# A change to a kernel

A Trainium2 kernel in raw Bass. Each change is traced through the code before it is run; then its result is given, and at the end why.

## The inputs

From the reference program:

~~~python
D_MODEL = 1024
BATCH = 1
SEQ = 512
DEPTH = 1
GDN_HEADS = 4
GDN_HEAD_DIM = 128
GDN_WIDTH = GDN_HEADS * GDN_HEAD_DIM
CONV_WIDTH = 4
GDN_CHUNK = 64
DSA_HEADS = 4
DSA_HEAD_DIM = 128
DSA_WIDTH = DSA_HEADS * DSA_HEAD_DIM
Q_RANK = 256
KV_RANK = 256
IDX_HEADS = 16
IDX_DIM = 64
IDX_TOPK_MAX = 256
Q_BLOCK = 128
REL_BUCKETS = 32
REL_MAX_DIST = 1024
PEER_HEADS = 8
PEER_KEYS = 128
PEER_EXPERTS = PEER_KEYS * PEER_KEYS
PEER_KEY_DIM = 256
PEER_TOPK = 16
PEER_BLOCK = 128
MIX_WIDTH = GDN_WIDTH + DSA_WIDTH
IN_SPLIT_SIZES = (GDN_WIDTH, GDN_WIDTH, GDN_WIDTH, GDN_WIDTH, GDN_HEADS, GDN_HEADS,
                  Q_RANK, KV_RANK, IDX_DIM, IDX_HEADS)
IN_WIDTH = sum(IN_SPLIT_SIZES)
EPS = 1e-6
F32 = jnp.float32
kernel_name = "hybrid_gdn_dsa_peer_block"
_drawn_inputs = setup_inputs
def setup_inputs(seed: int = 0) -> dict:
    key = jax.random.key(seed)
    ks = jax.random.split(key, 24)
    nrm = lambda k, shape, s: jax.random.normal(k, shape, F32) * s
    gain = lambda k, shape: 1.0 + 0.02 * jax.random.normal(k, shape, F32)
    dt = jnp.exp(jax.random.uniform(ks[4], (DEPTH, GDN_HEADS), F32, math.log(1e-3), math.log(1e-1)))
    return {
        "x": nrm(ks[0], (BATCH, SEQ, D_MODEL), 1.0),
        "ln1_g": gain(ks[1], (DEPTH, D_MODEL)),
        "w_in": nrm(ks[2], (DEPTH, D_MODEL, IN_WIDTH), D_MODEL ** -0.5),
        "conv_w": nrm(ks[3], (DEPTH, CONV_WIDTH, 3 * GDN_WIDTH), CONV_WIDTH ** -0.5),
        "a_log": jnp.log(jax.random.uniform(ks[5], (DEPTH, GDN_HEADS), F32, 1.0, 16.0)),
        "dt_bias": dt + jnp.log(-jnp.expm1(-dt)),
        "gdn_norm_g": gain(ks[6], (DEPTH, GDN_HEAD_DIM)),
        "q_norm_g": gain(ks[7], (DEPTH, Q_RANK)),
        "kv_norm_g": gain(ks[8], (DEPTH, KV_RANK)),
        "w_q_up": nrm(ks[9], (DEPTH, Q_RANK, DSA_WIDTH), Q_RANK ** -0.5),
        "w_qidx_up": nrm(ks[10], (DEPTH, Q_RANK, IDX_HEADS * IDX_DIM), Q_RANK ** -0.5),
        "w_kv_up": nrm(ks[11], (DEPTH, KV_RANK, 2 * DSA_WIDTH), KV_RANK ** -0.5),
        "idx_ln_g": gain(ks[12], (DEPTH, IDX_DIM)),
        "idx_ln_b": nrm(ks[13], (DEPTH, IDX_DIM), 0.02),
        "w_out": nrm(ks[14], (DEPTH, MIX_WIDTH, D_MODEL), MIX_WIDTH ** -0.5),
        "ln2_g": gain(ks[15], (DEPTH, D_MODEL)),
        "peer_w_query": nrm(ks[16], (DEPTH, D_MODEL, PEER_HEADS * PEER_KEY_DIM), D_MODEL ** -0.5),
        "peer_sub_keys_1": nrm(ks[17], (DEPTH, PEER_HEADS, PEER_KEYS, PEER_KEY_DIM // 2), (PEER_KEY_DIM // 2) ** -0.5),
        "peer_sub_keys_2": nrm(ks[18], (DEPTH, PEER_HEADS, PEER_KEYS, PEER_KEY_DIM // 2), (PEER_KEY_DIM // 2) ** -0.5),
        "peer_u": nrm(ks[19], (DEPTH, PEER_EXPERTS, D_MODEL), D_MODEL ** -0.5),
        "peer_v": nrm(ks[20], (DEPTH, PEER_EXPERTS, D_MODEL), PEER_HEADS ** -0.5),
        "rel_bias": nrm(ks[21], (REL_BUCKETS, DSA_HEADS), 0.5),
        "final_g": gain(ks[22], (D_MODEL,)),
    }
def setup_inputs(seed=0):
    import zlib
    import numpy as np
    out = dict(_drawn_inputs(seed))
    spreads = {}
    factors = {'gdn_norm_g': 21.178,
     'q_norm_g': 3.041,
     'kv_norm_g': 5.239,
     'idx_ln_g': 3.426,
     'idx_ln_b': 3.719,
     'final_g': 7.969,
     'ln2_g': 7.972}
    for name, (base, spread) in spreads.items():
        noise = np.random.default_rng([zlib.crc32(name.encode()), seed]).standard_normal(out[name].shape)
        drawn = base * np.exp(spread * noise) if base else spread * noise
        out[name] = __import__('jax').numpy.asarray(drawn.astype(out[name].dtype))
    for name, factor in factors.items():
        out[name] = (out[name] * factor).astype(out[name].dtype)
    return out
~~~

## The kernel

This version passes the check below. Parts that the changes do not touch are left out, as marked.

~~~python
from contextlib import ExitStack
import math
import numpy as np
import concourse.bass as bass
from concourse import mybir
F32 = mybir.dt.float32
F32R = mybir.dt.float32r
U32 = mybir.dt.uint32
ACT = mybir.ActivationFunctionType
ALU = mybir.AluOpType
AX = mybir.AxisListType
P = 128
T = 512
NB = T // P
D = 1024
DC = D // P
H = 4
# ... lines 18 to 21 left out
IH, IDIM = 16, 64
# ... lines 23 to 27 left out
PAD = CONV - 1
# ... lines 29 to 31 left out
NEG = -1e30
TAKEN = -3.0e38
OUT_OF_REACH = -2.0e38
C_ID, C_ONES, C_CUM, C_STRICT, C_SAME, C_HALF0, C_ANTI, C_IOTA, C_M0, C_MT = 0, 1, 2, 3, 4, 5, 7, 8, 9, 10
# ... lines 36 to 39 left out
def constants():
# ... lines 41 to 68 left out
class Tables:
    def __init__(self, nc, outer):
        self.nc = nc
        self.held = []
        self.bank = [outer.enter_context(nc.psum_tensor(f"bank{i}", [P, T], F32)) for i in range(8)]
        self.cst = outer.enter_context(nc.sbuf_tensor("cst", [P, C_N * P], F32))
        self.vec = outer.enter_context(nc.sbuf_tensor("vec", [P, V_N], F32))
# ... lines 76 to 82 left out
    def c(self, k, n=1):
        return self.cst[:, k * P:(k + n) * P]
    def per_block(self, k):
        return self.cst[:, k * P:(k + 1) * P].unsqueeze(1).to_broadcast([P, NB, P])
def blocks(ap):
    return ap.rearrange("p (b c) -> p b c", b=NB)
def pairs(eng, cuts, body):
    for k, (a, b) in enumerate(zip(cuts, cuts[1:])):
        if b - a == 1:
            body(a, k)
# ... lines 93 to 99 stand in the diff
        t.sem(f"{tag}_{k}") for k in ("w_high", "w_low", "summed", "stored", "high", "low"))
    side = side(stored) if side else {}
    if fetch:
        arrived, tables_in = [t.sem(f"{tag}_arrived{c}") for c in range(DC // 2)], t.sem(f"{tag}_tables_in")
        norm_cols = slice(0, (C_ONES + 1) * P)
    plain = ((0, 1, n // 2), lambda u, s, k: None)
    if gain is not None:
        squared, added, rooted, inverted, normed = (
            t.sem(f"{tag}_{k}") for k in ("squared", "added", "rooted", "inverted", "normed"))
    with ExitStack() as ctx:
        raw = ctx.enter_context(nc.sbuf_tensor(f"{tag}_raw", [P, 2, D], F32))
# ... lines 111 to 117 stand in the diff
        with nc.Block() as block:
            @block.sync
            def _(sp):
                def load(u, k):
                    for s in range(2):
                        if k:
                            sp.wait_ge(w_low, 2 * u + s - 1)
                        sp.dma_start(raw[:, s, :], w_d[2 * u + s]).then_inc(loaded[s], 16)
                if fetch:
                    x_d, cst_d, vec_d = fetch
                    sp.dma_start(t.cst[:, norm_cols], cst_d[:, norm_cols]).then_inc(tables_in, 16)
                    for c in range(DC // 2):
                        sp.dma_start(source[:, 2 * c:2 * c + 2, :], x_d[:, 2 * c:2 * c + 2, :]).then_inc(arrived[c], 16)
                    sp.dma_start(t.vec[:], vec_d).then_inc(tables_in, 16)
                pairs(sp, (0, 1, n // 2), load)
                if fetch:
                    rest = slice(norm_cols.stop, C_N * P)
                    sp.dma_start(t.cst[:, rest], cst_d[:, rest]).then_inc(tables_in, 16)
                    sp.wait_ge(tables_in, 48)
            @block.scalar
            def _(act):
                a = nc.scalar.activation
                cuts, other = side.get("scalar", plain)
                def w_split(u, s, first):
# ... lines 142 to 144 left out
                    a(whi[:, s, :], raw[:, s, :], ACT.Copy).then_inc(w_high, 1)
                def store(u, s):
                    if add is None:
                        act.wait_ge(summed, 2 * u + s + 1)
                        a(dest(2 * u + s), t.bank[s][:], ACT.Copy).then_inc(stored, 1)
                def pair(u, k):
# ... lines 151 to 155 left out
                    if k == 0:
                        if gain is not None:
# ... lines 158 to 160 left out
                            a(root[:, 0, :], t.bank[7][:], ACT.Ln, scale=1.0 / D,
                              bias=t.vec[:, V_EPS:V_EPS + 1]).then_inc(rooted, 1)
                            act.wait_ge(rooted, 1)
                            a(root[:, 1, :], root[:, 0, :], ACT.Exp, scale=-0.5).then_inc(inverted, 1)
                        for c in range(DC):
                            if gain is not None:
                                act.wait_ge(normed, c + 1)
                            a(hi[:, c, :], y[:, c, :], ACT.Copy).then_inc(high, 1)
                if gain is not None:
                    for c in range(DC):
                        if fetch and c % 2 == 0:
                            act.wait_ge(arrived[c // 2], 16)
                        a(y[:, c, :], source[:, c, :], ACT.Square).then_inc(squared, 1)
# ... lines 174 to 177 left out
            def _(dve):
# ... lines 179 to 184 left out
                def store(u, s):
                    if add is not None:
                        dve.wait_ge(summed, 2 * u + s + 1)
                        nc.vector.tensor_tensor(dest(2 * u + s), add(2 * u + s), t.bank[s][:],
                                                ALU.add).then_inc(stored, 1)
# ... lines 190 to 209 left out
            def _(pe):
# ... lines 211 to 234 left out
def convolution(t, proj, conv, sq, root):
# ... lines 236 to 240 left out
    def side(stored):
        def vector(u, s, k):
            if k in (1, 2):
                j = 2 * (u - 1) + s
                for tap in range(CONV):
                    weight = v[:, bass.ds(V_CONV + j * CONV + tap, 1)]
                    if tap == 0:
                        nc.vector.wait_ge(stored, j + 1)
                        nc.vector.tensor_scalar(conv[:, j, :], proj[:, j, 0:T], weight, None,
                                                ALU.mult).then_inc(taps, 1)
                    else:
                        nc.vector.wait_ge(taps, CONV * j + tap)
                        nc.vector.scalar_tensor_tensor(conv[:, j, :], proj[:, j, tap:tap + T], weight, conv[:, j, :],
                                                       ALU.mult, ALU.add).then_inc(taps, 1)
            elif k == 3:
# ... lines 256 to 259 left out
                nc.vector.scalar_tensor_tensor(conv[:, j, :], conv[:, j, :], v[:, bass.ds(V_QK + j, 1)],
                                               root[:, s, :], ALU.mult, ALU.mult).then_inc(normed, 1)
        def scalar(u, s, k):
            if k in (2, 3, 4):
                j = 2 * (u - 2) + s
                nc.scalar.wait_ge(taps, CONV * (j + 1))
                nc.scalar.activation(conv[:, j, :], conv[:, j, :], ACT.Silu).then_inc(silu, 1)
                if k == 2:
                    nc.scalar.wait_ge(silu, j + 1)
                    nc.scalar.activation(sq[:, j, :], conv[:, j, :], ACT.Square).then_inc(squared, 1)
            if k in (4, 5):
                j = 2 * (u - 1) + s
                nc.scalar.wait_ge(stored, j + 1)
                z = proj[:, j, PAD:PAD + T]
                nc.scalar.activation(z, z, ACT.Silu).then_inc(silu, 1)
            if k in (4, 5, 6):
# ... lines 276 to 279 left out
                nc.scalar.activation(root[:, s, :], t.bank[2 + s][:], ACT.Sqrt,
                                     bias=v[:, V_EPS:V_EPS + 1]).then_inc(rooted, 1)
# ... lines 282 to 284 left out
                nc.tensor.wait_ge(squared, j + 1)
                if k == 3:
                    nc.tensor.wait_ge(rooted, j - 1)
                nc.tensor.matmul(t.bank[2 + s][:], t.c(C_ONES), sq[:, j, :], start=True,
                                 stop=True).then_inc(sumsq, 1)
        return {"vector": ((0, 1, NQKV, NQKV + 1, NPAIR), vector),
# ... lines 291 to 304 stand in the diff
            return ctx.enter_context(nc.sbuf_tensor("gdn_" + name, shape, F32))
        keyed = sb("keyed", [P, 2 * H, T])
        sq = sb("sq", [P, 2 * H, T])
        ab = sb("ab", [P, NB, 8])
        small = sb("small", [P, 16, 16])
        ghalf = sb("ghalf", [P, 2, 16])
# ... lines 311 to 316 left out
        qk = conv[:, 0:2 * H]
        kbg, kdec, vb = keyed[:, 0:H], keyed[:, H:2 * H], conv[:, 2 * H:3 * H]
# ... lines 319 to 322 left out
        csq = tmp[:, 6, :]
        lsq = at
        latent = [proj[:, CQ0 + i, PAD:PAD + T] for i in range(4)]
        keys_i = proj[:, KI0, PAD:PAD + T]
        sm = [small[:, i, :] for i in range(16)]
        xa, nx, z, u1, lnu, eq, rat, sp_, g, ebb, beta, gcol, eg_col, egam, beg, ea = sm
# ... lines 329 to 334 stand in the diff
                def link(ins):
                    chain[0] += 1
                    ins.then_inc(s["chain"], 1)
                    dve.wait_ge(s["chain"], chain[0])
                tt_, ts = nc.vector.tensor_tensor, nc.vector.tensor_scalar
                stt = nc.vector.scalar_tensor_tensor
                dve.wait_ge(s["ab_t"], 1)
                link(nc.vector.tensor_copy(ab[:], blocks(t.bank[7][:])[:, :, 0:8]))
                r3 = lambda ap: ap.rearrange("p (b h) -> p b h", h=H)
                link(tt_(r3(xa), ab[:, :, 0:H], v[:, V_DTB:V_DTB + H].unsqueeze(1).to_broadcast([P, NB, H]), ALU.add))
                link(ts(nx, xa, -1.0, None, ALU.mult))
                tt_(nx, nx, xa, ALU.min).then_inc(s["ab"], 1)
                dve.wait_ge(s["exps"], 3)
                ts(u1, z, 1.0, None, ALU.add).then_inc(s["u1"], 1)
                dve.wait_ge(s["u1"], 1)
                link(ts(eq, u1, 1.0, None, ALU.is_equal))
                link(stt(rat, u1, -1.0, eq, ALU.add, ALU.add))
                link(nc.vector.reciprocal(rat, rat))
                link(tt_(rat, rat, z, ALU.mult))
                dve.wait_ge(s["log"], 1)
                link(tt_(lnu, lnu, eq, ALU.add))
                link(tt_(rat, rat, lnu, ALU.mult))
                link(stt(sp_, xa, 0.0, rat, ALU.max, ALU.add))
                tt_(r3(g), r3(sp_), ea[:, 0:H].unsqueeze(1).to_broadcast([P, NB, H]), ALU.mult).then_inc(s["chain"], 1)
                chain[0] += 1
                dve.wait_ge(s["chain"], chain[0])
                ts(g, g, -1.0, None, ALU.mult).then_inc(s["g"], 1)
# ... lines 362 to 369 left out
                tt_(beg, beta, eg_col, ALU.mult).then_inc(s["beg"], 1)
                dve.wait_ge(s["beg"], 1)
                def spread(h):
                    tt_(blocks(gl), t.per_block(C_CUM), by_block(g)(h), ALU.mult).then_inc(s["gl"], 1)
                def differences(h):
                    dve.wait_ge(s["grow"], h + 1)
                    link(tt_(blocks(dif), blocks(t.bank[0][:]), by_block(gcol)(h), ALU.subtract))
                    ts(pos, dif, 0.0, None, ALU.max).then_inc(s["dif"], 1)
                    ts(neg, dif, 0.0, None, ALU.min).then_inc(s["dif"], 1)
                def first_level(h):
# ... lines 380 to 383 left out
                    tt_(blocks(tt[:, h, :]), t.per_block(C_ID), blocks(tt[:, h, :]), ALU.subtract).then_inc(s["prep"], 1)
                spread(0)
                for h in range(H):
# ... lines 387 to 392 left out
                    tt_(blocks(vb[:, h, :]), blocks(t.bank[2][:]), by_block(beta)(h), ALU.mult).then_inc(s["taken"], 1)
# ... lines 394 to 403 left out
                    tt_(am[h % 2], t.bank[3][:], dn, ALU.mult).then_inc(s["a"], 1)
                    tt_(attn[:, h, :], t.bank[4][:], dt, ALU.mult).then_inc(s["qk"], 1)
# ... lines 406 to 408 left out
                for level in range(1, LEVELS):
                    for h in range(H):
                        if level > 1:
                            dve.wait_ge(s["x"], H * (level - 2) + h + 1)
                        tt_(blocks(mt_u[:, h, :]), blocks(at[:, h, :]), t.per_block(C_MT + level),
                            ALU.mult).then_inc(s["mt"], 1)
# ... lines 415 to 458 left out
            def _(act):
# ... lines 460 to 494 left out
                for n in range(NCH):
# ... lines 496 to 501 left out
                    if n in (2, 3, 4):
                        k, width = n - 2, (RANK, RANK, IDIM)[n - 2]
                        act.wait_ge(s["lsum"], k + 1)
                        a(log_inv[k], t.bank[1 + k][:], ACT.Ln, scale=1.0 / width,
                          bias=v[:, V_EPS:V_EPS + 1]).then_inc(s["llog"], 1)
# ... lines 507 to 522 left out
            def _(pe):
# ... lines 524 to 601 left out
                for n in range(NCH):
# ... lines 603 to 623 left out
                    if n == 0:
                        pe.wait_ge(s["u"], H)
                        mm(t.bank[0][:], t.c(C_SAME), keys_i, start=True, stop=True).then_inc(s["mean"], 1)
                    if n in (1, 2):
                        pe.wait_ge(s["lsq"], 2 * n)
                        mm(t.bank[n][:], ones, lsq[:, 2 * n - 2, :], start=True, stop=False)
                        mm(t.bank[n][:], ones, lsq[:, 2 * n - 1, :], start=False, stop=True).then_inc(s["lsum"], 1)
                    if n == 3:
                        pe.wait_ge(s["csq"], 1)
                        mm(t.bank[3][:], t.c(C_SAME), csq, start=True, stop=True).then_inc(s["lsum"], 1)
                for h in range(H):
                    pe.wait_ge(s["osq"], h + 1)
                    if h == 1:
                        pe.wait_ge(s["llog"], 1)
# ... lines 638 to 659 stand in the diff
        kin = proj[:, KI0, PAD:PAD + T]
        slid = sb("slid", [P, H, T])
        up = sb("up", [P, NUP, T])
        vt = sb("vt", [P, NB, H * P])
        bias = sb("bias", [P, H, T])
        w_idx = sb("w_idx", [P, NB, IH])
        relu = sb("relu", [P, 2, T])
        score = sb("score", [P, NB, T])
        best = sb("best", [P, 8])
        pr, prt = sb("pr", [P, 2, T]), sb("prt", [P, 2, T])
        lg = sb("lg", [P, 2, T])
        peak, total = sb("peak", [P, 2]), sb("total", [P, 2])
        units = [(b, h) for b in range(NB) for h in range(H)]
        with nc.Block() as block:
            @block.sync
            def _(sp):
# ... lines 676 to 682 stand in the diff
                sp.wait_ge(s["strip_out"], 16)
                for h in range(H):
                    sp.dma_start(slid[:, h, :], bass.AP(strip_d.tensor, h * W, [[1, P], [1, T]])).then_inc(s["slid"], 16)
# ... lines 686 to 694 stand in the diff
                    for i in range(IH):
                        act.wait_ge(s["dots"], n + 1)
                        if n >= 2:
# ... lines 698 to 703 stand in the diff
                    if u >= 2:
                        act.wait_ge(s["prob_t"], u - 1)
                    a(pr[:, u % 2, 0:S], lg[:, u % 2, 0:S], ACT.Exp, bias=peak[:, u % 2:u % 2 + 1],
                      accum_out=total[:, u % 2:u % 2 + 1]).then_inc(s["exp"], 1)
                def store(u):
                    b, h = units[u]
                    act.wait_ge(s["pv"], u + 1)
                    a(mix[:, H + h, b * P:(b + 1) * P], t.bank[6 + u % 2][:, 0:P], ACT.Copy).then_inc(s["mixed"], 1)
                exps(0)
                for u, (b, h) in enumerate(units):
                    S = (b + 1) * P
                    if u + 1 < len(units):
                        exps(u + 1)
                    act.wait_ge(s["prob_t"], u + 1)
                    if u >= 2:
                        act.wait_ge(s["pv"], u - 1)
                    a(prt[:, u % 2, 0:S], t.bank[4 + u % 2][:, 0:S], ACT.Copy).then_inc(s["turned"], 1)
                    if u:
                        store(u - 1)
# ... lines 723 to 736 stand in the diff
                def link(ins):
                    chain[0] += 1
                    ins.then_inc(s["chain"], 1)
# ... lines 740 to 756 stand in the diff
                    dve.wait_ge(s["relu"], n + 1)
                    if i == 0:
                        ts(score[:, b, 0:S], relu[:, n % 2, 0:S], w_idx[:, b, i:i + 1], None, ALU.mult).then_inc(s["score"], 1)
                    else:
                        dve.wait_ge(s["score"], n)
                        stt(score[:, b, 0:S], relu[:, n % 2, 0:S], w_idx[:, b, i:i + 1], score[:, b, 0:S],
                            ALU.mult, ALU.add).then_inc(s["score"], 1)
                def take_best(b, k):
                    sc = score[:, b, 0:(b + 1) * P]
                    if k == 0:
                        dve.wait_ge(s["fenced"], b)
                    link(nc.vector.max(best[:], sc))
                    link(nc.vector.match_replace(sc, best[:], sc, TAKEN))
                    if k == ROUNDS - 1:
                        ts(sc, sc, TAKEN, NEG, ALU.not_equal, ALU.mult).then_inc(s["masked"], 1)
                def logits(u):
                    b, h = units[u]
                    S, o = (b + 1) * P, (NB - 1 - b) * P
                    l = lg[:, u % 2, 0:S]
                    if u == 0:
                        dve.wait_ge(s["bias_m"], 1)
# ... lines 778 to 782 left out
                    link(stt(l, t.bank[u % 2][:, 0:S], P ** -0.5, bias[:, h, o:o + S], ALU.mult, ALU.add))
                    if b:
                        link(tt_(l, l, score[:, b, 0:S], ALU.add))
                    nc.vector.tensor_reduce(peak[:, u % 2:u % 2 + 1], l, AX.X, ALU.max, negate=True).then_inc(s["peak"], 1)
                def probabilities(u):
                    S = (units[u][0] + 1) * P
                    r = total[:, u % 2:u % 2 + 1]
                    dve.wait_ge(s["exp"], u + 1)
                    link(nc.vector.reciprocal(r, r))
                    ts(pr[:, u % 2, 0:S], pr[:, u % 2, 0:S], r, None, ALU.mult).then_inc(s["prob"], 1)
                for i in range(IH):
                    accumulate(1, i)
                for b in range(2, NB):
# ... lines 796 to 806 stand in the diff
            @block.tensor
# ... lines 808 to 824 stand in the diff
                        elif j < K0:
# ... lines 826 to 848 stand in the diff
                    for i in range(IH):
                        if n >= 4:
                            pe.wait_ge(s["relu"], n - 3)
                        rows = slice(IDIM * (i % 2), IDIM * (i % 2) + IDIM)
# ... lines 853 to 859 stand in the diff
                    b, h = units[u]
                    if u >= 2:
                        pe.wait_ge(s["peak"], u - 1)
                    mm(t.bank[u % 2][:, 0:(b + 1) * P], up[:, h, b * P:(b + 1) * P], up[:, K0 + h, 0:(b + 1) * P],
                       start=True, stop=True).then_inc(s["logits"], 1)
                def values(u):
# ... lines 866 to 869 left out
                    for k in range(b + 1):
                        last = mm(t.bank[6 + u % 2][:, 0:P], vt[:, k, h * P:(h + 1) * P], prt[:, u % 2, k * P:(k + 1) * P],
# ... lines 872 to 886 left out
def route_stage(t, qy, hi, lo, u_d, keys_d, gates_d, active_d):
# ... lines 888 to 899 left out
    with ExitStack() as ctx:
        def sb(name, shape, dt=F32):
            return ctx.enter_context(nc.sbuf_tensor("rt_" + name, shape, dt))
# ... lines 903 to 934 left out
        with nc.Block() as block:
            @block.sync
            def _(sp):
                sp.dma_start(keys, keys_d).then_inc(s["keys"], 16)
                def load(e, par, free):
                    if free:
                        sp.wait_ge(u_low, e - 1)
                    sp.dma_start(u_raw[:, par, :], u_d[e]).then_inc(ld_u[par], 16)
                def store(e, par):
                    sp.wait_ge(active, e + 1)
                    sp.dma_start(active_d[e], act_s[:, par, :]).then_inc(kept_a[par], 16)
                load(0, 0, False)
                load(1, 1, False)
                load(2, 0, True)
                load(3, 1, True)
                store(0, 0)
                with sp.Fori(2, N // 2) as i:
                    for par in range(2):
                        load(2 * i + par, par, True)
                        store(2 * i + par - 3, 1 - par)
                store(N - 3, 1)
                store(N - 2, 0)
                store(N - 1, 1)
                for par in range(2):
                    sp.wait_ge(kept_a[par], 16 * (N // 2))
            @block.scalar
            def _(act):
# ... lines 962 to 1030 left out
            def _(pool):
                def low(e, par):
                    pool.wait_ge(u_high, e + 1)
                    nc.gpsimd.tensor_tensor(u_lo[:, par, :], u_raw[:, par, :], u_hi[:, par, :].bitcast(F32),
                                            ALU.subtract).then_inc(u_low, 1)
                with pool.Fori(0, N // 2) as i:
                    for par in range(2):
                        low(2 * i + par, par)
            @block.vector
            def _(dve):
# ... lines 1041 to 1137 left out
            def _(pe):
# ... lines 1139 to 1182 left out
def value_stage(t, v_d, gates_d, active_d):
# ... lines 1184 to 1188 left out
    with ExitStack() as ctx:
        def sb(name, shape, dt=F32):
            return ctx.enter_context(nc.sbuf_tensor("va_" + name, shape, dt))
# ... lines 1192 to 1202 left out
        with nc.Block() as block:
            @block.sync
            def _(sp):
                def pair(i, q, head):
                    u = 2 * i + q
                    if not head:
                        sp.wait_ge(gated, 2 * u - 2)
                    sp.dma_start(gate[:, q], gates_d[:, :, bass.ds(2 * u, 2), :]).then_inc(ld_g[q], 16)
                    for j in range(2):
                        e = 2 * u + j
                        if not (head and q == 0):
                            sp.wait_ge(v_low, e - 1)
                        sp.dma_start(v_raw[:, j, :], v_d[:, e, :]).then_inc(ld_v[j], 16)
                        if not (head and q == 0):
                            sp.wait_ge(gated, e - 1)
                        sp.dma_start(act_s[:, j, :], active_d[e]).then_inc(ld_w[j], 16)
                run(sp, pair)
            @block.scalar
            def _(act):
                def pair(i, q, head):
                    u = 2 * i + q
                    for j in range(2):
                        e = 2 * u + j
                        act.wait_ge(ld_v[j], 16 * (u + 1))
                        if not (head and q == 0):
                            act.wait_ge(second, e - 1)
                        nc.scalar.activation(v_hi[:, j, :], v_raw[:, j, :], ACT.Copy).then_inc(v_high, 1)
                        act.wait_ge(gated, e + 1)
                        nc.scalar.activation(w_hi[:, j, :], w[:, j, :], ACT.Copy).then_inc(w_high, 1)
                run(act, pair)
            @block.vector
            def _(dve):
                def minus(out, a, high, done):
                    nc.vector.tensor_tensor(out, a, high.bitcast(F32), ALU.subtract).then_inc(done, 1)
                def pair(i, q, head):
                    u = 2 * i + q
                    dve.wait_ge(ld_g[q], 16 * (i + 1))
                    for j in range(2):
                        e = 2 * u + j
                        dve.wait_ge(ld_w[j], 16 * (u + 1))
                        chunks = [ap[:, j, :].rearrange("p (c n) -> p c n", n=CH) for ap in (w, act_s)]
                        nc.vector.tensor_tensor(chunks[0], chunks[1], gate[:, q, :, j, :], ALU.mult).then_inc(gated, 1)
                        dve.wait_ge(v_high, e + 1)
                        minus(v_lo[:, j, :], v_raw[:, j, :], v_hi[:, j, :], v_low)
                        dve.wait_ge(w_high, e + 1)
                        minus(w_lo[:, j, :], w[:, j, :], w_hi[:, j, :], w_low)
                run(dve, pair)
            @block.tensor
            def _(pe):
                mm = nc.tensor.matmul
                def slot(i, j, start=False, stop=False):
                    e = 2 * i + j
                    pe.wait_ge(v_low, e + 1)
                    pe.wait_ge(w_low, e + 1)
                    for d in range(DC):
                        bank, cols = t.bank[d][:], slice(d * P, (d + 1) * P)
                        mm(bank, v_hi[:, j, cols], w_hi[:, j, :], start=start, stop=False)
                        mm(bank, v_hi[:, j, cols], w_lo[:, j, :], start=False, stop=False)
                        last = mm(bank, v_lo[:, j, cols], w_hi[:, j, :], start=False, stop=stop)
                    last.then_inc(second, 1)
                slot(0, 0, start=True)
                slot(0, 1)
                with pe.Fori(1, N // 2 - 1) as i:
                    slot(i, 0)
                    slot(i, 1)
                slot(N // 2 - 1, 0)
                slot(N // 2 - 1, 1, stop=True)
def final_stage(t, x, gain, out_d):
# ... lines 1271 to 1273 left out
    with ExitStack() as ctx:
        sq = ctx.enter_context(nc.sbuf_tensor("final_sq", [P, DC, T], F32))
# ... lines 1276 to 1278 left out
        with nc.Block() as block:
            @block.sync
            def _(sp):
                for c in range(DC):
                    sp.wait_ge(normed, c + 1)
                    sp.dma_start(out_d[:, c, :], y[:, c, :]).then_inc(stored, 16)
                sp.wait_ge(stored, 16 * DC)
            @block.scalar
            def _(act):
                a = nc.scalar.activation
                for c in range(DC):
                    act.wait_ge(added, c + 1)
                    a(sq[:, c, :], x[:, c, :], ACT.Square).then_inc(squared, 1)
                act.wait_ge(summed, 1)
                a(log[:], t.bank[0][:], ACT.Ln, scale=1.0 / D, bias=t.vec[:, V_EPS:V_EPS + 1]).then_inc(logged, 1)
                act.wait_ge(logged, 1)
                a(inv[:], log[:], ACT.Exp, scale=-0.5).then_inc(inverted, 1)
            @block.tensor
            def _(pe):
                for c in range(DC):
                    pe.wait_ge(squared, c + 1)
                    last = nc.tensor.matmul(t.bank[0][:], t.c(C_ONES), sq[:, c, :],
                                            start=c == 0, stop=c == DC - 1)
                last.then_inc(summed, 1)
            @block.vector
            def _(dve):
                for c in range(DC):
                    nc.vector.tensor_tensor(x[:, c, :], x[:, c, :], t.bank[c][:], ALU.add).then_inc(added, 1)
                dve.wait_ge(added, DC)
                dve.wait_ge(inverted, 1)
                for c in range(DC):
                    nc.vector.scalar_tensor_tensor(y[:, c, :], x[:, c, :], t.vec[:, gain + c:gain + c + 1],
                                                   inv[:], ALU.mult, ALU.mult).then_inc(normed, 1)
def build(nc, a):
    with ExitStack() as outer:
        t = Tables(nc, outer)
        x = outer.enter_context(nc.sbuf_tensor("x_stream", [P, DC, T], F32))
        with ExitStack() as mixers:
# ... lines 1317 to 1322 stand in the diff
                    with nc.Block() as block:
                        @block.vector
                        def _(dve):
                            nc.vector.memset(proj[:, :, 0:PAD], 0.0).then_inc(zeroed, 1)
# ... lines 1327 to 1339 stand in the diff
                lo = split.enter_context(nc.sbuf_tensor("mix_lo", [P, DC, T], F32R))
                project_stage(t, "out", a["w_out"], DC, mix, None, hi, lo, lambda i: x[:, i, :],
                              add=lambda i: x[:, i, :])
        t.free_semaphores()
        with ExitStack() as peer:
            hi = peer.enter_context(nc.sbuf_tensor("h2_hi", [P, DC, T], F32R))
            lo = peer.enter_context(nc.sbuf_tensor("h2_lo", [P, DC, T], F32R))
            with ExitStack() as route:
                qy = route.enter_context(nc.sbuf_tensor("qy", [P, 2 * PH, T], F32))
                project_stage(t, "query", a["w_query"], 2 * PH, x, V_LN2, hi, lo, lambda i: qy[:, i, :])
                route_stage(t, qy, hi, lo, a["u"], a["keys"], a["gates"], a["active"])
# ... lines 1351 to 1392 left out
def kernel(**inputs):
# ... lines 1394 to 1399 left out
    a["strip"] = nc.dram_tensor("strip_scratch", (H, T + P), F32).ap()
# ... lines 1401 to 1406 left out
~~~

## The check

Each version is built for the chip and then run in the instruction-level simulator with its race detector on. The run must end, and the outputs must be finite and agree with the reference within bounds. A version can fail by a data race, a semaphore race, a deadlock, NaN or inf, wrong values, a read of memory that it has not written, or a refusal by the build. The simulator fills memory that was never written with NaN and refuses most reads of bytes that still belong to an earlier tile.

## Change 1, to the kernel above

~~~diff
--- before.py
+++ after.py
@@ -93,7 +93,7 @@
         else:
             with eng.Fori(a, b) as u:
                 body(u, k)
-def project_stage(t, tag, w_d, n, source, gain, hi, lo, dest, add=None, side=None, fetch=None):
+def project_stage(t, tag, w_d, n, source, gain, hi, lo, dest, add=None, side=None, y=None, fetch=None):
     nc = t.nc
     loaded = [t.sem(f"{tag}_loaded{s}") for s in range(2)]
     w_high, w_low, summed, stored, high, low = (
@@ -111,7 +111,8 @@
         whi = ctx.enter_context(nc.sbuf_tensor(f"{tag}_whi", [P, 2, D], F32R))
         wlo = ctx.enter_context(nc.sbuf_tensor(f"{tag}_wlo", [P, 2, D], F32R))
         if gain is not None:
-            y = ctx.enter_context(nc.sbuf_tensor(f"{tag}_y", [P, DC, T], F32))
+            if y is None:
+                y = ctx.enter_context(nc.sbuf_tensor(f"{tag}_y", [P, DC, T], F32))
             root = ctx.enter_context(nc.sbuf_tensor(f"{tag}_root", [P, 2, T], F32))
         else:
             y = source
@@ -291,14 +292,14 @@
                 "scalar": ((0, 1, 2, NQKV, NQKV + 1, NQKV + 2, NQKV + 3, NPAIR), scalar),
                 "tensor": ((0, 1, NQKV, NQKV + 1, NPAIR - 1, NPAIR), tensor)}
     return side
-def delta_stage(t, proj, conv, mix):
+def delta_stage(t, proj, conv, mix, wqi, wqi_d):
     nc = t.nc
     s = {n: t.sem("gdn_" + n) for n in (
         "chain", "ab_t", "ab", "exps", "u1", "log",
         "g", "beta", "cums", "g_col", "decays", "beg", "gl", "grow", "dif", "exp3", "dmask", "tiles_t", "kk",
         "taken", "qk", "a", "a_t", "at", "prep", "mt", "x", "xs", "tx", "level", "uw_t", "u", "w", "zero",
         "ws", "vnew", "out", "o_copy", "ds", "state", "osq", "ossq", "olog", "oinv", "mixed",
-        "lsq", "mean", "centred", "csq", "lsum", "llog", "linv", "latents", "kin")}
+        "wqi", "lsq", "mean", "centred", "csq", "lsum", "llog", "linv", "latents", "kin")}
     v = t.vec
     with ExitStack() as ctx:
         def sb(name, shape):
@@ -329,6 +330,10 @@
         def by_block(ap):
             return lambda h: ap.rearrange("p (b h) -> p b h", h=H)[:, :, h:h + 1].to_broadcast([P, NB, P])
         with nc.Block() as block:
+            @block.sync
+            def _(sp):
+                sp.dma_start(wqi[:], wqi_d).then_inc(s["wqi"], 16)
+                sp.wait_ge(s["wqi"], 16)
             @block.vector
             def _(dve):
                 chain = [0]
@@ -638,22 +643,24 @@
                     if h >= 2:
                         pe.wait_ge(s["olog"], h - 1)
                     mm(t.bank[h % 2][:], ones, sq[:, h, :], start=True, stop=True).then_inc(s["ossq"], 1)
-def sparse_stage(t, proj, mix, wq_d, wqi_d, wkv_d, rel_d, buckets_d, strip_d):
+def sparse_stage(t, proj, mix, wqi, wq_d, wkv_d, rel_d, buckets_d, strip_d):
     nc = t.nc
     s = {n: t.sem("dsa_" + n) for n in (
-        "chain", "wq", "wqi", "wkv", "rel", "w_t", "w", "up", "up_out", "v_up", "v_out", "strip", "strip_s", "strip_out", "slid", "flip",
+        "chain", "wq", "wkv", "rel", "w_t", "w", "up", "up_out", "v_up", "v_out", "strip", "strip_s", "strip_out", "slid", "flip",
         "bias", "bias_m", "dots", "relu", "score", "fenced", "masked", "logits", "centre", "peak", "exp", "prob",
         "prob_t", "turned", "pv", "mixed")}
     v = t.vec
     NUP = H + IH // 2 + H
     QI0, K0 = H, H + IH // 2
+    order = list(range(QI0, K0)) + list(range(QI0)) + list(range(K0, NUP))
+    dots = (NB - 1) * IH
     W = T + P
     ROUNDS = TOPK // 8
     assert ROUNDS == IH == 4 * H
     with ExitStack() as ctx:
         def sb(name, shape):
             return ctx.enter_context(nc.sbuf_tensor("dsa_" + name, shape, F32))
-        wq, wqi = sb("wq", [P, 2, H * P]), sb("wqi", [P, 2, IH * IDIM])
+        wq = sb("wq", [P, 2, H * P])
         wkv = sb("wkv", [P, 2, 2, H * P])
         rel, buckets, strip = sb("rel", [BUCKETS, H]), sb("buckets", [BUCKETS, W]), sb("strip", [H, W])
         lat = proj[:, CQ0:CQ0 + 4, PAD:PAD + T]
@@ -676,7 +683,6 @@
                 sp.dma_start(rel[:], rel_d).then_inc(s["rel"], 16)
                 sp.dma_start(buckets[:], buckets_d).then_inc(s["rel"], 16)
                 sp.dma_start(wq[:], wq_d).then_inc(s["wq"], 16)
-                sp.dma_start(wqi[:], wqi_d).then_inc(s["wqi"], 16)
                 sp.dma_start(wkv[:], wkv_d).then_inc(s["wkv"], 16)
                 sp.wait_ge(s["strip_s"], 2)
                 sp.dma_start(strip_d, strip[:]).then_inc(s["strip_out"], 16)
@@ -686,9 +692,11 @@
             @block.scalar
             def _(act):
                 a = nc.scalar.activation
-                for j in range(NUP):
-                    act.wait_ge(s["up"], j + 1)
-                    a(up[:, j, :], t.bank[j % 4][:], ACT.Copy).then_inc(s["up_out"], 1)
+                def take_up(n):
+                    act.wait_ge(s["up"], n + 1)
+                    a(up[:, order[n], :], t.bank[n % 4][:], ACT.Copy).then_inc(s["up_out"], 1)
+                for n in range(IH // 2):
+                    take_up(n)
                 n = 0
                 for b in range(1, NB):
                     S = (b + 1) * P
@@ -698,6 +706,14 @@
                             act.wait_ge(s["score"], n - 1)
                         a(relu[:, n % 2, 0:S], t.bank[n % 4][:, 0:S], ACT.Relu).then_inc(s["relu"], 1)
                         n += 1
+                for h in range(H):
+                    act.wait_ge(s["flip"], h + 1)
+                    a(bias[:, h, :], t.bank[6 + h % 2][:], ACT.Copy).then_inc(s["bias"], 1)
+                for n in range(IH // 2, NUP):
+                    take_up(n)
+                for b in range(NB):
+                    act.wait_ge(s["v_up"], b + 1)
+                    a(vt[:, b, :], t.bank[4 + b % 2][:], ACT.Copy).then_inc(s["v_out"], 1)
                 def exps(u):
                     S = (units[u][0] + 1) * P
                     act.wait_ge(s["peak"], u + 1)
@@ -723,14 +739,14 @@
                 store(len(units) - 1)
             @block.gpsimd
             def _(pool):
-                pool.wait_ge(s["bias"], H)
-                nc.gpsimd.affine_select(out=bias[:], in_=bias[:], pattern=[[0, H], [-1, T]], base=T - P,
-                                        channel_multiplier=1, compare_op=ALU.is_ge, fill=NEG).then_inc(s["bias_m"], 1)
                 for b in range(1, NB):
                     pool.wait_ge(s["score"], b * IH)
                     own = score[:, b, b * P:(b + 1) * P]
                     nc.gpsimd.affine_select(out=own, in_=own, pattern=[[-1, P]], base=0, channel_multiplier=1,
                                             compare_op=ALU.is_ge, fill=OUT_OF_REACH).then_inc(s["fenced"], 1)
+                pool.wait_ge(s["bias"], H)
+                nc.gpsimd.affine_select(out=bias[:], in_=bias[:], pattern=[[0, H], [-1, T]], base=T - P,
+                                        channel_multiplier=1, compare_op=ALU.is_ge, fill=NEG).then_inc(s["bias_m"], 1)
             @block.vector
             def _(dve):
                 chain = [0]
@@ -740,17 +756,11 @@
                     dve.wait_ge(s["chain"], chain[0])
                 tt_, ts = nc.vector.tensor_tensor, nc.vector.tensor_scalar
                 stt = nc.vector.scalar_tensor_tensor
+                dve.wait_ge(s["w_t"], 1)
+                ts(w_idx[:], blocks(t.bank[7][:])[:, :, 8:8 + IH], IH ** -0.5 * IDIM ** -0.5, None, ALU.mult).then_inc(s["w"], 1)
                 dve.wait_ge(s["strip"], 1)
                 nc.vector.tensor_copy(strip[:, 0:T], t.bank[4][0:H, :]).then_inc(s["strip_s"], 1)
                 nc.vector.tensor_copy(strip[:, T:W], t.bank[5][0:H, 0:P]).then_inc(s["strip_s"], 1)
-                dve.wait_ge(s["w_t"], 1)
-                ts(w_idx[:], blocks(t.bank[7][:])[:, :, 8:8 + IH], IH ** -0.5 * IDIM ** -0.5, None, ALU.mult).then_inc(s["w"], 1)
-                for b in range(NB):
-                    dve.wait_ge(s["v_up"], b + 1)
-                    nc.vector.tensor_copy(vt[:, b, :], t.bank[4 + b % 2][:]).then_inc(s["v_out"], 1)
-                for h in range(H):
-                    dve.wait_ge(s["flip"], h + 1)
-                    nc.vector.tensor_copy(bias[:, h, :], t.bank[6 + h % 2][:]).then_inc(s["bias"], 1)
                 dve.wait_ge(s["w"], 1)
                 def accumulate(b, i):
                     n, S = (b - 1) * IH + i, (b + 1) * P
@@ -796,11 +806,10 @@
                     for i in range(IH):
                         accumulate(b, i)
                         take_best(b - 1, i)
+                for k in range(ROUNDS):
+                    take_best(NB - 1, k)
                 logits(0)
                 for u in range(len(units)):
-                    if u < 2 * H:
-                        for k in range(2):
-                            take_best(NB - 1, 2 * u + k)
                     if u + 1 < len(units):
                         logits(u + 1)
                     probabilities(u)
@@ -808,17 +817,13 @@
             def _(pe):
                 mm, tr = nc.tensor.matmul, nc.tensor.transpose
                 ident, ones = t.c(C_ID), t.c(C_ONES)
-                pe.wait_ge(s["rel"], 32)
-                mm(t.bank[4][0:H, :], rel[:], buckets[:, 0:T], start=True, stop=True)
-                mm(t.bank[5][0:H, 0:P], rel[:], buckets[:, T:W], start=True, stop=True).then_inc(s["strip"], 1)
                 for b in range(NB):
                     last = tr(t.bank[7][:, b * P:(b + 1) * P], proj[:, AB0, PAD + b * P:PAD + (b + 1) * P], ident)
                 last.then_inc(s["w_t"], 1)
-                for j in range(NUP):
-                    if j in (0, QI0, K0):
-                        pe.wait_ge(s["wq" if j < QI0 else "wqi" if j < K0 else "wkv"], 16)
-                    if j >= 4:
-                        pe.wait_ge(s["up_out"], j - 3)
+                def up_project(n):
+                    j = order[n]
+                    if n >= 4:
+                        pe.wait_ge(s["up_out"], n - 3)
                     for c in range(2):
                         if j < QI0:
                             left, right = wq[:, c, j * P:(j + 1) * P], lat[:, c, :]
@@ -826,23 +831,14 @@
                             left, right = wqi[:, c, (j - QI0) * P:(j - QI0 + 1) * P], lat[:, c, :]
                         else:
                             left, right = wkv[:, c, 0, (j - K0) * P:(j - K0 + 1) * P], lat[:, 2 + c, :]
-                        last = mm(t.bank[j % 4][:], left, right, start=c == 0, stop=c == 1)
+                        last = mm(t.bank[n % 4][:], left, right, start=c == 0, stop=c == 1)
                     last.then_inc(s["up"], 1)
-                pe.wait_ge(s["strip_s"], 2)
-                for b in range(NB):
-                    if b >= 2:
-                        pe.wait_ge(s["v_out"], b - 1)
-                    for c in range(2):
-                        last = mm(t.bank[4 + b % 2][:], lat[:, 2 + c, b * P:(b + 1) * P], wkv[:, c, 1, :],
-                                  start=c == 0, stop=c == 1)
-                    last.then_inc(s["v_up"], 1)
-                pe.wait_ge(s["w"], 1)
-                for h in range(H):
-                    pe.wait_ge(s["slid"], 16 * H)
-                    if h >= 2:
-                        pe.wait_ge(s["bias"], h - 1)
-                    mm(t.bank[6 + h % 2][:], t.c(C_ANTI), slid[:, h, :], start=True, stop=True).then_inc(s["flip"], 1)
-                pe.wait_ge(s["up_out"], NUP)
+                for n in range(IH // 2):
+                    up_project(n)
+                pe.wait_ge(s["rel"], 32)
+                mm(t.bank[4][0:H, :], rel[:], buckets[:, 0:T], start=True, stop=True)
+                mm(t.bank[5][0:H, 0:P], rel[:], buckets[:, T:W], start=True, stop=True).then_inc(s["strip"], 1)
+                pe.wait_ge(s["up_out"], IH // 2)
                 n = 0
                 for b in range(1, NB):
                     S = (b + 1) * P
@@ -853,7 +849,26 @@
                         mm(t.bank[n % 4][:, 0:S], up[rows, QI0 + i // 2, b * P:(b + 1) * P], kin[rows, 0:S],
                            start=True, stop=True).then_inc(s["dots"], 1)
                         n += 1
-                pe.wait_ge(s["relu"], n)
+                pe.wait_ge(s["w"], 1)
+                pe.wait_ge(s["slid"], 16 * H)
+                for h in range(H):
+                    if h >= 2:
+                        pe.wait_ge(s["bias"], h - 1)
+                    mm(t.bank[6 + h % 2][:], t.c(C_ANTI), slid[:, h, :], start=True, stop=True).then_inc(s["flip"], 1)
+                pe.wait_ge(s["relu"], dots)
+                pe.wait_ge(s["wq"], 16)
+                pe.wait_ge(s["wkv"], 16)
+                for n in range(IH // 2, NUP):
+                    up_project(n)
+                pe.wait_ge(s["strip_s"], 2)
+                for b in range(NB):
+                    if b >= 2:
+                        pe.wait_ge(s["v_out"], b - 1)
+                    for c in range(2):
+                        last = mm(t.bank[4 + b % 2][:], lat[:, 2 + c, b * P:(b + 1) * P], wkv[:, c, 1, :],
+                                  start=c == 0, stop=c == 1)
+                    last.then_inc(s["v_up"], 1)
+                pe.wait_ge(s["up_out"], NUP)
                 pe.wait_ge(s["bias"], H)
                 pe.wait_ge(s["v_out"], NB)
                 def logits(u):
@@ -1317,6 +1332,7 @@
             mix = mixers.enter_context(nc.sbuf_tensor("mix", [P, 2 * H, T], F32))
             with ExitStack() as inner:
                 proj = inner.enter_context(nc.sbuf_tensor("proj", [P, NPROJ, PAD + T + 1], F32))
+                wqi = inner.enter_context(nc.sbuf_tensor("w_qidx", [P, 2, IH * IDIM], F32))
                 with ExitStack() as gdn:
                     conv = gdn.enter_context(nc.sbuf_tensor("conv", [P, QKV_T, T], F32))
                     zeroed = t.sem("pad_zeroed")
@@ -1327,13 +1343,12 @@
                     with ExitStack() as split:
                         hi = split.enter_context(nc.sbuf_tensor("h1_hi", [P, DC, T], F32R))
                         lo = split.enter_context(nc.sbuf_tensor("h1_lo", [P, DC, T], F32R))
-                        conv_sq = split.enter_context(nc.sbuf_tensor("conv_sq", [P, 2 * H, T], F32))
+                        h1 = split.enter_context(nc.sbuf_tensor("h1", [P, DC, T], F32))
                         conv_root = split.enter_context(nc.sbuf_tensor("conv_root", [P, 2, T], F32))
                         project_stage(t, "in", a["w_in"], NPROJ, x, V_LN1, hi, lo, lambda i: proj[:, i, PAD:PAD + T],
-                                      side=convolution(t, proj, conv, conv_sq, conv_root),
-                                      fetch=(a["x"], a["constants"], a["vectors"]))
-                    delta_stage(t, proj, conv, mix)
-                sparse_stage(t, proj, mix, a["w_q_up"], a["w_qidx_up"], a["w_kv_up"], a["rel_bias"],
+                                      side=convolution(t, proj, conv, h1, conv_root), y=h1, fetch=(a["x"], a["constants"], a["vectors"]))
+                    delta_stage(t, proj, conv, mix, wqi, a["w_qidx_up"])
+                sparse_stage(t, proj, mix, wqi, a["w_q_up"], a["w_kv_up"], a["rel_bias"],
                              a["buckets"], a["strip"])
             with ExitStack() as split:
                 hi = split.enter_context(nc.sbuf_tensor("mix_hi", [P, DC, T], F32R))
~~~

### Trace

1. The hunks, in order.
 - `project_stage` gains `y=None`. Its own `_y` buffer is allocated only if none is passed.
 - `delta_stage` takes `wqi, wqi_d`, gains semaphore `wqi` and a sync block that loads `wqi`.
 - `sparse_stage` loses the `wqi` load, buffer and semaphore, and gains `order` and `dots`.
 - ACT: `take_up` runs 8 tiles before the relus. The `bias` copies, 8 more tiles and the `vt` copies follow; the bias and `vt` copies come over from DVE.
 - Pool: the three fences now precede the bias fence.
 - DVE: `w` before `strip`; `take_best(NB - 1, k)` runs whole before `logits(0)`.
 - PE: new order w_t, 8 up tiles, strip, dots, flips, 8 up tiles, v, attention.
 - `build`: `wqi` lives in `inner`; `h1` serves both as `y` and as the convolution's `sq`.

2. `h1` has two roles. As `y` it is read into `hi` by `a(hi[:, c, :], y[:, c, :], ACT.Copy)`, and the low part must also come from it (that line is left out). As `sq` it is written by `nc.scalar.activation(sq[:, j, :], conv[:, j, :], ACT.Square)`. Sizes agree: `[P, 2 * H, T]` and `[P, DC, T]` are both 8 tiles. Could the first square overwrite a chunk still needed for `lo`? With k=2, u=2, s=0, j=0: ACT waits `taps` >= 4, and tap 0 of j=0 waits `stored` >= 1. `stored` follows `summed` >= 1, which the full product for output tile 0 raises. That product contracts all 8 chunks of both `hi` and `lo`, so every reader of `y` has finished. ACT itself also waits on `summed` before `store`. The last square is u=5, s=1, j=7, later still. The PE wait on `low` is in left-out lines that the change does not touch, and the product is meaningless without it. The overwrite comes after the reads.

3. The name `y`: both branches of `if gain is not None` leave it bound, and the calls for "out" and "query" pass `add` by keyword or nothing, so the new parameter shifts no argument. `y` is written by Square before anyone reads it, as before.

4. `wqi` is `[P, 2, 1024]` F32, 8192 bytes per partition. The sync block issues `sp.dma_start(wqi[:], wqi_d).then_inc(s["wqi"], 16)` and waits for 16 before leaving its block. The sparse PE reads `wqi` with no wait of its own. Does the end of the block order it? Sync holds the block until the data has landed, and the table loads use the same shape: `sp.wait_ge(tables_in, 48)` ends one block and later blocks read `t.cst` freely. The writer thus completes before the first read. Full 16 is what the Trainium skill's DMA page requires for landed data.

5. Space. During "in", `wqi` adds 8192 bytes while merging `conv_sq` with `_y` saves 16384. The sparse total is unchanged, since `wqi` only moves outwards. `delta_stage` grows by 8192; its printed members (x 16384, mix 16384, conv 24576, wqi 8192, keyed and sq 32768, plus cst, vec, proj, ab, small and ghalf) leave some room, but its other buffers are left out, so a total cannot be formed.

6. Up tiles, first half. `order` is 4..11, 0..3, 12..15. At n=0, j=4, bank 0 takes `wqi` columns 0..127; ACT copies bank 0 to `up[:, 4, :]`. At n=4 PE waits `up_out` >= 1, bank 0 free. At n=7 it waits 4. Then `pe.wait_ge(s["up_out"], IH // 2)` waits 8 before dots, covering both the reads of `up[rows, QI0 + i // 2]` and banks 0..3. Only tiles 4..11 are read by dots.

7. Strip and `w`. PE writes bank 7, then up tiles, then banks 4 and 5; DVE waits `w_t`, then `strip`, in that same order. Strip needs only `rel` >= 32 and ACT's `take_up`. Sync then waits `strip_s` and fetches `slid`. No cycle.

8. Dots: 48 in all. n=4 waits `relu` >= 1; n=47 waits 44. ACT at n=2 waits `score` >= 1; DVE's accumulate n waits `relu` >= n+1. Relu slot n%2 is rewritten only after accumulate n-2. DVE interleaves `take_best(1, i)` with b=2, which at i=0 waits `fenced` >= 1. Pool gives that after `score` >= 16. Had the bias fence remained first on Pool, it would wait for `bias`, which now follows all relus; the moved fences avoid that loop. `take_best(3, 0)` waits `fenced` >= 3, reached at `score` >= 48, with all 48 accumulates already issued.

9. Flips. PE waits `w` >= 1 for bank 7 and `slid` >= 64. Flip 0 and 1 use banks 6 and 7; flip 2 waits `bias` >= 1, now raised by ACT. ACT reaches it after relu 47, which needs `score` >= 46, raised by DVE without any dependence on flips. Pool then waits `bias` >= 4 and raises `bias_m`, which `logits(0)` awaits. No circular wait remains.

10. Second half. The removed per-group waits on `wq` and `wkv` are replaced by two explicit waits at 16. `relu` >= 48 frees banks 0..3 before n=8; n=8 waits `up_out` >= 5, already true; n=12 waits 9, which frees bank 0 of n=8. n=15 uses bank 3 after 12. ACT drains 8..15 in step.

11. `vt`: PE waits `strip_s` >= 2 before banks 4 and 5, and b=2 waits `v_out` >= 1. ACT copies banks 4/5 after its last `take_up`. Could ACT miss PE's order? Both use bias, up 8..15, v. Before attention PE waits `up_out` 16, `bias` 4, `v_out` 4, so banks 0/1, 6/7 and 4/5 are clear, and `up` and `vt` are complete. ACT reading PSUM and writing SBUF F32 is legal.

12. The early finish of `take_best(3, ...)`: the `ts` that raises `masked` now lies well before b=3 logits; b=0 logits skip `score`. `best` is guarded by `link`. The wait on `masked` is in left-out lines of `logits`, untouched, and the count still reaches 3.

13. Forecast: no fault is found. The riskiest new access is the `sq` write into `h1`, closed by `act.wait_ge(summed, 2 * u + s + 1)` and the taps wait behind it. The residue is the unformed space total of `delta_stage`. A pass is expected.

Verdict before the run: it passes the check (chance of passing: 88 in 100).

### Result

The version passed the check.

## Why change 1 passed

A near version deadlocked:

~~~text
DeadlockException: Deadlock detected!
simulate(): machine quiescent with 43 timeline(s) still parked — deadlock:
  core 0 I-2230: parked on SemWait { wait: SyncWait { sync_type: semaphore, id: 200, ant_name: Some("dsa_score"), wait_mode: sem_ge_imm, wait_value: Some(18), wait_reg: None }, receive_overhead_ns: 8 }
  core 0 I-2476: parked on SemWait { wait: SyncWait { sync_type: semaphore, id: 196, ant_name: Some("dsa_bias"), wait_mode: sem_ge_imm, wait_value: Some(4), wait_reg: None }, receive_overhead_ns: 8 }
[cut]
~~~

From that version to this one:

~~~diff
--- before.py
+++ after.py
@@ -740,7 +740,4 @@
             @block.gpsimd
             def _(pool):
-                pool.wait_ge(s["bias"], H)
-                nc.gpsimd.affine_select(out=bias[:], in_=bias[:], pattern=[[0, H], [-1, T]], base=T - P,
-                                        channel_multiplier=1, compare_op=ALU.is_ge, fill=NEG).then_inc(s["bias_m"], 1)
                 for b in range(1, NB):
                     pool.wait_ge(s["score"], b * IH)
@@ -748,4 +745,7 @@
                     nc.gpsimd.affine_select(out=own, in_=own, pattern=[[-1, P]], base=0, channel_multiplier=1,
                                             compare_op=ALU.is_ge, fill=OUT_OF_REACH).then_inc(s["fenced"], 1)
+                pool.wait_ge(s["bias"], H)
+                nc.gpsimd.affine_select(out=bias[:], in_=bias[:], pattern=[[0, H], [-1, T]], base=T - P,
+                                        channel_multiplier=1, compare_op=ALU.is_ge, fill=NEG).then_inc(s["bias_m"], 1)
             @block.vector
             def _(dve):
~~~

The easiest place to break was the GpSimd order. Change 1 moves the four `bias` copies from VectorE to ScalarE, after all 48 relus, and the flips feeding them after the dots. So `pool.wait_ge(s["bias"], H)` can be met only late, while `take_best` needs the fences early. The passing version issues the three fences first.

The near version put the bias wait first, closing a cycle. `take_best(1, 0)` waits `fenced` >= 1 after `accumulate(2, 0)`, so `score` stops at 17. Relu n=18 needs 17 and runs; relu n=19 waits `score` >= 18, the value at I-2230. The four `bias` copies stand behind that relu, so `bias` cannot reach 4, the value at I-2476. The message prints no engines; the likely ones are ScalarE and GpSimd. The VectorE wait on `fenced` is not in the lines shown; it follows from the code.

With fences first, GpSimd needs only `score` >= 16, 32 and 48, which do not need `bias`. The old kernel, with the bias wait first, was safe because flips and VectorE `bias` copies preceded the dots.

The deciding rule comes from code and message: waits behind a blocked wait on one queue are not reached. The near version on a chip: not run.

The trace in hindsight. Step 8 decided it: it saw that a bias fence kept first on GpSimd would wait for `bias`, "which now follows all relus"; step 9 closed the opposite direction with relu 47 needing `score` >= 46. Recounted: 48 dots, last PE wait 44, `masked` reaching 3. Step 2 leaned on left-out matmul and low-part lines, and its last square u=5 on an unprinted `NQKV`; step 5 left the `delta_stage` total unformed; step 12 leaned on an unprinted `masked` wait. The pass settles for this check that the build found space and that no race on `h1` or `wqi` was reported; it settles nothing about the chip.

To carry over. When a producer moves later on one engine, check every in-order queue that waits for it first, and whether work queued behind that wait is needed for the producer to be reached.
